# A change to a kernel

A Trainium2 kernel in raw Bass. Each change is traced through the code before it is run; then its result is given, and at the end why.

## The inputs

From the reference program:

~~~python
D_MODEL = 1024
BATCH = 1
SEQ = 1024
DEPTH = 1
N_MIXERS = 2
N_HYENA_LAYERS = (DEPTH + N_MIXERS - 1) // N_MIXERS
N_NA_LAYERS = DEPTH // N_MIXERS
GRID_W = 64
RMS_EPS = 1e-6
HY_SHORT_CONV = 3
HY_EMB_DIM = 33
HY_N_BANDS = (HY_EMB_DIM - 1) // 2
HY_FILTER_WIDTH = 64
HY_FAST_DECAY_PCT = 0.3
HY_SLOW_DECAY_PCT = 1.5
HY_DECAY_TARGET = 1e-2
NA_HEADS = 16
NA_HEAD_DIM = D_MODEL // NA_HEADS
NA_KH = 8
NA_KW = 16
FFN_HIDDEN = -(-8 * D_MODEL // (3 * 256)) * 256
CTX_LEN = 256
GLA_HEADS = 4
GLA_DK = 128
GLA_DV = 256
GLA_KW = GLA_HEADS * GLA_DK
GLA_VW = GLA_HEADS * GLA_DV
GATE_RANK = 16
GATE_NORM = 16.0
CHUNK = 64
ROPE_BASE = 10000.0
POOL_WINDOWS = (2, 4, 8, 16)
POOL_GROUPS = 4
POOL_W = D_MODEL
POOL_GW = POOL_W // POOL_GROUPS
EPS = 1e-6
IN_SPLITS = (GLA_KW, GLA_KW, GLA_VW, GLA_VW, GATE_RANK, GATE_RANK, POOL_W, POOL_W, D_MODEL, D_MODEL)
D_IN = 2 * GLA_KW + 2 * GLA_VW + 2 * GATE_RANK + 2 * POOL_W + 2 * D_MODEL
_drawn_inputs = setup_inputs
def setup_inputs(seed=0):
    out = dict(first_inputs(seed))
    for name, value in second_inputs(seed + 1).items():
        if name != "x":
            out[name + "_2"] = value
    return out
def setup_inputs(seed=0):
    import zlib
    import numpy as np
    out = dict(_drawn_inputs(seed))
    spreads = {}
    factors = {'norm_mix': 2.866,
     'norm_ffn': 10.955,
     'norm_final': 7.892,
     'hy_b_in': 3.208,
     'hy_conv_b': 3.071,
     'hy_f_b1': 8.0,
     'hy_f_b2': 8.0,
     'hy_f_b3': 8.0,
     'hy_f_freq': 8.0,
     'hy_decay': 3.054,
     'b_mod_2': 4.713,
     'hy_b_out': 8.0,
     'ctx_2': 3.375,
     'gla_norm_g_2': 5.334,
     'pool_scale_2': 5.01}
    for name, (base, spread) in spreads.items():
        noise = np.random.default_rng([zlib.crc32(name.encode()), seed]).standard_normal(out[name].shape)
        drawn = base * np.exp(spread * noise) if base else spread * noise
        out[name] = __import__('jax').numpy.asarray(drawn.astype(out[name].dtype))
    for name, factor in factors.items():
        out[name] = (out[name] * factor).astype(out[name].dtype)
    return out
~~~

## The kernel

This version passes the check below. Parts that the changes do not touch are left out, as marked.

~~~python
from contextlib import ExitStack
import numpy as np
import concourse.bass as bass
from concourse import mybir
F32 = mybir.dt.float32
F32R = mybir.dt.float32r
ACT = mybir.ActivationFunctionType
ALU = mybir.AluOpType
ds = bass.ds
P = 128
D = 1024
T = 1024
KT = D // P
# ... lines 14 to 29 left out
PAD = 8
# ... lines 31 to 59 left out
PAIRS = N2 // 2
# ... lines 61 to 69 left out
ZPANELS = range(4, 16)
def tap_values_of(n):
    return range(2 * (n - 6), 2 * (n - 5)) if 6 <= n < 14 else ()
# ... lines 73 to 75 left out
for _n in ZPANELS:
    ZTAP += [("panel", _n)] + [("value", _m) for _m in tap_values_of(_n)] + [("spread", _m) for _m in tap_spreads_of(_n)]
def ztap_aux(*job):
    return len([j for j in ZTAP[:ZTAP.index(job)] if j[0] != "panel"]) + 1
PHASES = [("mlp0", 1, 0), ("zin0", 1, 1), ("zin1", 1, 1), ("norm1", 1, 0), ("zin2", 1, 1), ("mlp1", 1, 0),
          ("zin3", 1, 1), ("mlp2", 1, 0), ("ztap", len(ZTAP), len(ZPANELS)), ("sfwd", len(SFWD), X0_SFWD),
          ("spec", 0, 0), ("inv", len(INV), 0), ("wout", 8, 8), ("first", 1, 1), ("norm2", 1, 0), ("second", 3, 3)]
# ... lines 83 to 94 left out
def item(kind, j, i=0):
    return RING.index((kind, j, i))
Q_JUMP = item("f", S_END - 1)
# ... lines 98 to 110 left out
TS = T // 2
J0, N0, A0 = {}, {}, {}
# ... lines 113 to 122 left out
assert N0["wout"] % 2 == 0
# ... lines 124 to 136 left out
    def wait(self, but=0):
        self.eng.wait_ge(self.sem, self.base + (self.n - but))
    def link(self, ins):
        self.do(ins)
        self.wait()
# ... lines 142 to 146 left out
def program(nc, d, out):
    ctx = ExitStack()
    with ctx:
# ... lines 150 to 161 left out
        RA = RH + 65536
        RX = RA + 65536
        RT = RX + 32768
        assert o_small + 568 <= o_raw and RT + 18880 <= nc.sbuf_usable_end
        K = 1024
# ... lines 167 to 179 left out
        H = at("H", [P, 2, KT, T], RH, F32R)
# ... lines 181 to 194 left out
        Hf = H[:, :, :, :].bitcast(F32)
        T2h = at("T2h", [P, 2, 4, TS], RA, F32R)
        T2t = at("T2t", [P, 2, 4, TS], RA)
        T3h = at("T3h", [P, 2, 4, TS], RA + 32 * K, F32R)
        T3t = at("T3t", [P, 2, 4, TS], RA + 32 * K)
        T4h = [at("T4hi", [P, 4, TS], RA + 24 * K, F32R), at("T4lo", [P, 4, TS], RA + 56 * K, F32R)]
        T4t = at("T4t", [P, 4, TS], RA + 56 * K)
        S1w, S2w = (at(f"S{x + 1}w", [P, 4, P], RT + 4 * K + 2 * K * x) for x in range(2))
# ... lines 203 to 212 left out
        S = at("S", [P, KT, T], RA)
# ... lines 214 to 284 left out
        act_chain, dve_chain = sem("act_chain"), sem("dve_chain")
# ... lines 286 to 309 left out
        class NormSems:
            def __init__(self, tag, chain=True, split=True, tiles=True):
# ... lines 312 to 316 left out
                if split:
                    self.hi, self.lo = sem(f"hi_{tag}"), sem(f"lo_{tag}")
        n1, n2 = NormSems("mix", tiles=False), NormSems("ffn", tiles=False)
        n3, ncx, n4 = NormSems("x2"), NormSems("ctx"), NormSems("fin2", split=False)
        nf1 = NormSems("fin", chain=False, split=False)
# ... lines 322 to 334 left out
        gr_in = [(filt_in, 208), (sem("gr_in1"), 0), (sem("gr_in2"), 0)]
        bs_in = [(sem("bs_in"), 0), (s1_out[0], 16 * (N2 // 4)), (s1_out[1], 16 * (N2 // 4))]
        kf_in = [(x_in[1 + u], 16) for u in range(3)] + [(g1_out[u], 16 * (N2 // 2 + N2 // 4)) for u in range(2)]
        def landed(ring, g):
            s, b = ring[g % len(ring)]
            return s, b + 16 * (g // len(ring) + 1)
        y_out = [sem(f"y_out{u}") for u in range(3)]
        y_late = sem("y_late")
        Y_HALVES = range(GROUPS - 2, GROUPS)
        def y_stored(g):
            return y_out[g % 3], 16 * (g // 3 + 1)
        def y_rows(g):
            b = 64 * (g % 2) + 32 * (g // 8) + g // 2 % 4
            return slice(b, b + 29, 4)
        skip_made, y_made, y_hi, y_lo = sem("skip_made"), sem("y_made"), sem("y_hi"), sem("y_lo")
        xr_in = sem("xr_in")
        gx_hi, gx_lo, gx0 = n2.hi, n2.lo, KT
        lrt_made, shift_made = n1.r0, n1.var
        R3 = ROT[1]
        shift_lr = cv[:, 0:1]
        sg_made, ff_prod, ff_hi, ff_lo = (sem(x) for x in ("sg_made", "ff_prod", "ff_hi", "ff_lo"))
        q_hi, q_lo, q_done, q_sum = (arg_made, 3), (tabs_made, N2), (decay_made, N2), (hb_made, 1)
        v1_made, u_made, d_out = (tap_sum, N2), (c_made, 24), (s_made, KT)
        t_sum, t_hi, t_lo = (skip_made, KT), (y_made, KT), (sn_made, PAIRS)
        t1_sum, t1_lo = (y_hi, KT), (y_lo, KT)
        gate_part, silu_part = (n1.sq, KT), (n1.acc, KT + 2)
# ... lines 361 to 367 stand in the diff
            kind, j, i = RING[m]
            if kind == "d":
                return quarter(wraw, i)
            return {0: quarter(wraw, 0), 2: quarter(wraw, 3), 5: quarter(wraw, 1)}[i]
        def panel_of(kind, j):
            return N0[f"{kind}{j}"]
        def raw_landed(n):
            return raw_in[n % 2], 16 * (n // 2 + 1)
        def d_done(j, o):
            if ("d", j, 0) in RING:
                return past(q_done, item("d", j, o // 2) + 1) if o % 2 else past(d_out, D_OUTS[j] + o // 2 + 1)
            if o % 4 == 3:
                return panel_done, N0[f"d{j}"] + o // 4 + 1
            return past(d_out, D_OUTS[j] + o - o // 4 + 1)
        def a_tile(f):
            return 4 + f % 2 if f < S_END else f - S_END
        def gate_panel(f):
            return ("first", 0) if f == 0 else ("second", 1) if f == 1 else (f"f{f}", 0)
        def up_panel(f):
            return ("second", 0) if f == 0 else ("second", 2) if f == 1 else (f"f{f}", 1)
        x_spilled, rot_in, cx_in = sem("x_spilled"), sem("rot_in"), sem("cx_in")
        gate_abs, gate_ln, wup_in = sem("gate_abs"), sem("gate_ln"), sem("wup_in")
        dif_made, exp_made, qk_made = sem("dif_made"), sem("exp_made"), sem("qk_made")
        key_hi_used = sin_made
        kdc_made, colexp = sem("kdc_made"), sem("colexp")
        state_made, sco_made = sem("state_made"), sem("sco_made")
# ... lines 394 to 424 left out
        def heads_pe(pe, h, free, panel_mm, first=False):
# ... lines 426 to 444 left out
            for k in range(KT + lag):
                if k < KT:
# ... lines 447 to 449 left out
                    last = panel_mm(p(3), n0 % 2, H, T, 8, (n3.lo, 0) if first else None, part=range(k, k + 1))
# ... lines 451 to 558 left out
        def heads_act(act, h, ch, first=False, last=False):
# ... lines 560 to 672 left out
        def heads_dve(dve, h, ch, first=False, last=False):
# ... lines 674 to 687 left out
            ch.link(V_.tensor_tensor(TT[1][:, :], TT[1][:, :], TT[0][:, :], ALU.subtract))
# ... lines 689 to 694 left out
            ch.link(V_.tensor_tensor(TT[3][:, :], TT[3][:, :], TT[2][:, :], ALU.subtract))
# ... lines 696 to 698 left out
            ch.link(V_.tensor_tensor(TT[3][:, :], TT[3][:, :], TT[2][:, :], ALU.subtract))
# ... lines 700 to 708 left out
            ch.link(V_.tensor_tensor(BBC[:, :, :], BBC[:, :, :], KDC[:, :, :], ALU.subtract))
# ... lines 710 to 715 left out
            ch.link(V_.tensor_tensor(BBC[:, 1, :], BBC[:, 1, :], KDC[:, 1, :], ALU.subtract))
# ... lines 717 to 719 left out
            for dr, t in ((0, TT[0]), (1, TT[3])):
                ch.link(V_.tensor_tensor(by_chunk(t[:, :]), by_chunk(BB[dr][:, :]), at_col(BB[dr][:, :], mids[dr]),
                                         ALU.subtract))
                V_.tensor_scalar(t[:, :], t[:, :], CLAMP, -CLAMP, ALU.min, ALU.max).then_inc(dif_made, 1)
            for dr in range(2):
                ch.do(V_.tensor_tensor(by_chunk(KDC[:, dr, :]), by_chunk(BBC[:, dr, :]), at_col(BBC[:, dr, :], mids[dr]),
                                       ALU.subtract))
            ch.wait()
            V_.tensor_scalar(KDC[:, :, :], KDC[:, :, :], CLAMP, -CLAMP, ALU.min, ALU.max).then_inc(dif_made, 1)
            for dr in range(2):
                ch.do(V_.tensor_tensor(dcol[dr][:, 0:8], BB[dr][:, ends[dr]::CH], BB[dr][:, mids[dr]::CH], ALU.subtract))
                i_ = V_.tensor_tensor(dcol[dr][:, 8:10], BBC[:, dr, ends[dr]::CH], BBC[:, dr, mids[dr]::CH], ALU.subtract)
# ... lines 732 to 811 left out
            if last:
                for q in range(2):
# ... lines 814 to 816 left out
                    V_.tensor_tensor(A[:, 1, O_ORDER[q], :], TT[q][:, :], A[:, 0, O_ORDER[q], :].bitcast(F32),
                                     ALU.subtract).then_inc(za_lo, 1)
# ... lines 819 to 833 left out
        def _(sp):
# ... lines 835 to 850 left out
            def panels(lo, hi):
                assert lo >= 2 and (hi - lo) % 2 == 0
                with sp.Fori(0, (hi - lo) // 2) as i:
                    for u in range(2):
                        n = lo + u + i * 2
                        sp.wait_ge(split_made, n - 1)
                        panel(n, (lo + u) % 2)
# ... lines 858 to 864 left out
            sp.wait_ge(n1.lo, KT)
# ... lines 866 to 902 left out
            for n in ZPANELS:
# ... lines 904 to 916 left out
            for m in range(N2):
# ... lines 918 to 924 left out
                if m == 11:
# ... lines 926 to 931 left out
                    sp.wait_ge(split_made, N0["wout"])
# ... lines 933 to 942 left out
            sp.wait_ge(panel_done, N0["wout"])
# ... lines 944 to 950 left out
            n = N0["wout"]
# ... lines 952 to 959 left out
            panels(N0["wout"] + 2, N0["second"] + 1)
# ... lines 961 to 980 left out
            def split_panels(lo, hi):
                for n in range(lo, hi):
# ... lines 983 to 991 left out
            sp.wait_ge(n2.lo, KT)
            for a in range(2):
                sp.dma_start(b12[:, a, :, :], Hf[:, a, 0:4, TS:T]).then_inc(b12_moved, 16)
            n = N0[f"f{S_FIRST}"]
            split_panels(N0["f2"], n + 2)
            def ring_panel(n, kind, j, i):
                sp.wait_ge(*past(q_lo, item(kind, j, i) + 1))
# ... lines 999 to 1077 left out
        def _(pool):
# ... lines 1079 to 1081 left out
            nc.gpsimd.tensor_tensor(wlo[:, 0, :, :], wraw[:, 0, :, :], whi[:, 0, :, :].bitcast(F32), ALU.subtract
                                    ).then_inc(split_made, 1)
            pool.wait_ge(split_made, 2)
            def pair(i, quick=False):
                for s in range(2):
# ... lines 1087 to 1092 left out
                    nc.gpsimd.tensor_tensor(wlo[:, s, :, :], wraw[:, s, :, :], whi[:, s, :, :].bitcast(F32),
                                            ALU.subtract).then_inc(split_made, 1)
            def rest(pairs_lo, pairs_hi):
                with pool.Fori(pairs_lo, pairs_hi) as i:
                    pair(i)
            rest(1, N0["wout"] // 2)
# ... lines 1099 to 1108 left out
            sub, add = ALU.subtract, ALU.add
            tt = nc.gpsimd.tensor_tensor
            def split(n):
                s = n % 2
                pool.wait_ge(*raw_landed(n))
                pool.wait_ge(panel_done, n - 1)
                nc.gpsimd.tensor_copy(whi[:, s, :, :], wraw[:, s, :, :]).then_inc(hi_made, 1)
                pool.wait_ge(hi_made, n + 1)
                tt(wlo[:, s, :, :], wraw[:, s, :, :], whi[:, s, :, :].bitcast(F32), sub).then_inc(split_made, 1)
            n_sum = 0
            def sum_(out, a, b, op):
                nonlocal n_sum
                tt(out, a, b, op).then_inc(t_sum[0], 1)
                n_sum += 1
                return n_sum
            def summed(n):
                pool.wait_ge(*past(t_sum, n))
            def moving_sums(k):
                sum_(T3t[:, 1, k, :], Hf[:, 0, k, TS:T], Hf[:, 1, k, TS:T], add)
                n = sum_(T3t[:, 0, k, :], Hf[:, 0, k + 4, TS:T], Hf[:, 1, k + 4, TS:T], add)
                sum_(T2t[:, 1, k, :], Hf[:, 0, k, 0:TS], Hf[:, 1, k, 0:TS], add)
                summed(n)
                n = sum_(T3t[:, 1, k, :], T3t[:, 0, k, :], T3t[:, 1, k, :], sub)
                sum_(T4t[:, k, :], Hf[:, 0, k + 4, 0:TS], Hf[:, 1, k + 4, 0:TS], add)
                summed(n)
                n = sum_(T2t[:, 1, k, :], T2t[:, 1, k, :], T3t[:, 1, k, :], add)
                summed(n)
                return sum_(T4t[:, k, :], T4t[:, k, :], T2t[:, 1, k, :], sub)
            def moving_low(k):
                for q, (lo, hi) in enumerate(((T3h[:, 1, k, :], T3h[:, 0, k, :]), (T2h[:, 1, k, :], T2h[:, 0, k, :]),
                                              (T4h[1][:, k, :], T4h[0][:, k, :]))):
                    pool.wait_ge(*past(t_hi, 3 * T_ORDER.index(k) + q + 1))
                    src = (T3t[:, 1, k, :], T2t[:, 1, k, :], T4t[:, k, :])[q]
                    tt(lo, src, hi.bitcast(F32), sub).then_inc(t_lo[0], 1)
            def first_sums(k):
                n = sum_(Ht[:, 1, k, TS:T], Hf[:, 0, k, TS:T], Hf[:, 1, k, TS:T], add)
                summed(n)
                n = sum_(Ht[:, 0, k, TS:T], Hf[:, 0, k, 0:TS], Hf[:, 1, k, 0:TS], add)
                summed(n)
                return sum_(Ht[:, 1, k, TS:T], Ht[:, 1, k, TS:T], Ht[:, 0, k, TS:T], sub)
            def first_low(k):
                pool.wait_ge(*past(t_hi, 12 + k + 1))
                tt(H[:, 1, k, TS:T], Ht[:, 1, k, TS:T], Hf[:, 0, k, TS:T], sub).then_inc(t_lo[0], 1)
            def weight_sums(f):
                n, q = panel_of("f", f), 4 * (f - S_FIRST)
                pool.wait_ge(*raw_landed(n + 1))
                if f > S_FIRST:
                    pool.wait_ge(*past(q_lo, item("f", f - 1, 6) + 1))
                tt(S1w[:, :, :], quarter(wraw, 2), quarter(wraw, 3), add).then_inc(q_sum[0], 1)
                pool.wait_ge(*raw_landed(n))
                pool.wait_ge(*past(q_sum, q + 1))
                tt(S2w[:, :, :], S1w[:, :, :], quarter(wraw, 0), sub).then_inc(q_sum[0], 1)
                tt(S3w[:, :, :], quarter(wraw, 0), quarter(wraw, 2), sub).then_inc(q_sum[0], 1)
            def low(m, src):
# ... lines 1163 to 1173 stand in the diff
                low(m + 3, S1w[:, :, :])
                pool.wait_ge(*past(q_sum, q + 3))
                low(m + 4, S3w[:, :, :])
                low(m + 5, raw_quarter(m + 5))
                pool.wait_ge(*past(q_sum, q + 4))
# ... lines 1179 to 1202 stand in the diff
                if f % 2 == 0:
                    m = item("d", f - 2)
                    for i in range(4):
                        low(m + i, raw_quarter(m + i))
            pool.sem_inc(hi_made, RING_PANELS)
            pool.sem_inc(split_made, RING_PANELS)
            n = N0[f"f{S_END}"]
            pool.wait_ge(*past(q_done, item("f", S_END - 1, 3) + 1))
            for k in range(4):
                pool.dma_start(H[:, :, k, TS:T], b12[:, :, k, :]).then_inc(b12_back[0], 16)
            for u in range(2):
                pool.wait_ge(*raw_landed(n + u))
                pool.wait_ge(*past(q_done, max(Q_LAST[2 * u], Q_LAST[2 * u + 1]) + 1))
                nc.gpsimd.tensor_copy(whi[:, u, :, :], wraw[:, u, :, :]).then_inc(hi_made, 1)
                pool.wait_ge(hi_made, n + u + 1)
                tt(wlo[:, u, :, :], wraw[:, u, :, :], whi[:, u, :, :].bitcast(F32), sub).then_inc(split_made, 1)
            rest(N0[f"d{S_END - 2}"] // 2, V_PANEL // 2)
            with pool.Fori(0, HEADS) as h:
                for q in range(HP // 2):
                    pair(h * (HP // 2) + (V_PANEL // 2 + q), quick=(q == 0))
            rest(V_PANEL // 2 + HEADS * HP // 2, NSPLIT // 2)
            if NSPLIT % 2:
                n = NSPLIT - 1
                pool.wait_ge(raw_in[0], (n // 2 + 1) * 16)
                pool.wait_ge(panel_done, n - 1)
                nc.gpsimd.tensor_copy(whi[:, 0, :, :], wraw[:, 0, :, :]).then_inc(hi_made, 1)
                pool.wait_ge(hi_made, n + 1)
                nc.gpsimd.tensor_tensor(wlo[:, 0, :, :], wraw[:, 0, :, :], whi[:, 0, :, :].bitcast(F32), ALU.subtract
# ... lines 1231 to 1250 left out
start=(q == 0 and w is whi and a == 0), stop=(q == nk - 1 and w is wlo))
# ... lines 1252 to 1291 left out
            project("zin0", 0, (n1.lo, 0))
# ... lines 1293 to 1452 left out
            def output(u, part=range(KT)):
                n = N0["wout"] + u
                if part[0] == 0:
                    pe.wait_ge(split_made, n + 1)
                    free("wout", u)
                last = panel_mm(ps[slot("wout", u)], n % 2, A, T, 8, (y_lo, 0), part=part)
# ... lines 1459 to 1465 left out
            project("first", 0, (n2.lo, 0))
            norm_sums("norm2", (TT[2], n2, KT + 2))
            project("second", 0)
            norm_spread("norm2", n2, nr)
# ... lines 1470 to 1489 left out
            def down(j):
                ph, ring = f"d{j}", ("d", j, 0) in RING
                for o in range(KT):
                    if ring:
                        m = item("d", j, o // 2)
# ... lines 1495 to 1512 left out
            def seven(f):
                ph, m0, q = f"f{f}", item("f", f), f - S_FIRST
# ... lines 1515 to 1569 left out
            pe.wait_ge(ncx.lo, KT)
# ... lines 1571 to 1638 left out
        def _(act):
# ... lines 1640 to 1713 left out
            for n in ZPANELS:
                o = ztap_job("panel", n)
                if n == ZPANELS[0]:
                    filter_layer(2)
                middle(evac[slot("ztap", o)], turn("ztap", o) + 1, n, (ca, cb_)[n % 2], n // 2 + 8 + 8 * (n % 2))
                if n == ZPANELS[0]:
                    for m in tap_values_of(n + 1):
# ... lines 1721 to 1723 left out
                for m in tap_values_of(n):
# ... lines 1725 to 1732 left out
                for m in tap_values_of(n + 1) if n > ZPANELS[0] else ():
# ... lines 1734 to 1816 left out
            residual_squares("wout", n2, X, "norm_ffn")
            rsqrt(n2)
            act.wait_ge(n2.rb, 1)
# ... lines 1820 to 1831 left out
            def moving_high(k, ready):
                act.wait_ge(*ready)
                for q, (hi, src) in enumerate(((T3h[:, 0, k, :], T3t[:, 1, k, :]), (T2h[:, 0, k, :], T2t[:, 1, k, :]),
                                               (T4h[0][:, k, :], T4t[:, k, :]))):
                    A_(hi, src, ACT.Copy).then_inc(t_hi[0], 1)
# ... lines 1837 to 1839 left out
            def high(m):
                kind, j, i = RING[m]
                n = panel_of(kind, j)
                if kind == "d":
                    act.wait_ge(*raw_landed(n + i // 2))
                    src = raw_quarter(m)
                elif i in (0, 2, 5):
                    act.wait_ge(*raw_landed(n + (i == 2)))
                    src = raw_quarter(m)
                else:
                    act.wait_ge(*past(q_sum, 4 * (j - S_FIRST) + {1: 2, 3: 1, 4: 3, 6: 4}[i]))
                    src = {1: S2w, 3: S1w, 4: S3w, 6: S2w}[i][:, :, :]
                if QPREV[m] is None:
                    act.wait_ge(panel_done, N0[f"d{S_FIRST - 3}"] + QSLOT[m] // 2 + 1)
                else:
                    act.wait_ge(*past(q_done, QPREV[m] + 1))
                A_(quarter(whi, QSLOT[m]), src, ACT.Copy).then_inc(q_hi[0], 1)
            def highs(lo, hi):
                for m in range(lo, min(hi, len(RING))):
                    high(m)
            def seven_act(f):
                m, q, ph = item("f", f), f - S_FIRST, f"f{f}"
                highs(m + 4, m + 5)
                act.wait_ge(*past(q_done, m + 1))
                act.wait_ge(ff_prod, f)
                A_(TT[0][:, 0:TS], ps[slot(ph, 0)][:, 0:TS], ACT.Copy).then_inc(v1_made[0], 1)
                highs(m + 5, m + 10)
                act.wait_ge(*past(gate_part, 2 * q + 1))
                A_(TT[0][:, 0:TS], TT[0][:, 0:TS], ACT.Silu).then_inc(silu_part[0], 1)
                highs(m + 10, m + 11)
# ... lines 1870 to 1883 stand in the diff
            first_high(2, past(t1_sum, 3))
            first_high(3, past(t1_sum, 4))
            ff_high(S_FIRST - 1)
            highs(1, 4)
            for f in range(S_FIRST, S_END):
                seven_act(f)
                if f % 2 == 0:
                    m = item("d", f - 2)
                    highs(m + 4, m + 8)
                    ff_high(f)
                else:
                    ff_high(f)
            act.wait_ge(crep_in, 32)
            A_(crep[:, :], crep[:, :], ACT.Silu).then_inc(silu_c, 1)
            for f in range(S_END, FTILES - 2):
                ff_silu(f)
                ff_high(f)
            act.wait_ge(cx_in, 32)
            for k in range(KT):
                square(ncx, CX[:, k, :], k, SS)
            ff_silu(FTILES - 2)
            ff_high(FTILES - 2)
            rsqrt(ncx, 2, cv, cr)
            ff_silu(FTILES - 1)
            ff_high(FTILES - 1)
            norm_hi(ncx, lambda k: HC[0][:, k, :], lambda k: mod[:, k, 1:2], SS)
# ... lines 1910 to 1945 left out
            act.wait_ge(n3.lo, KT - 1)
# ... lines 1947 to 2052 left out
        def _(dve):
# ... lines 2054 to 2075 left out
            def norm_tiles(n, phase, src, gain, hi=None, lo=None, shift=None, ring=TT, width=T):
                r = ps[slot(phase, 0)][:, 0:width]
                def low(k):
                    dve.wait_ge(n.hi, k + 1)
                    V_.scalar_tensor_tensor(out=lo(k), in0=ring[k % 2][:, :], scalar=shift(k), in1=hi(k).bitcast(F32),
                                            op0=ALU.add, op1=ALU.subtract).then_inc(n.lo, 1)
                dve.wait_ge(n.rb, 1)
                for k in range(KT):
                    if k >= 2 and hi is not None:
                        dve.wait_ge(n.lo, k - 1)
                    V_.scalar_tensor_tensor(out=src(k) if hi is None else ring[k % 2][:, :], in0=src(k),
                                            scalar=gain(k), in1=r, op0=ALU.mult, op1=ALU.mult).then_inc(n.h, 1)
                    if k and hi is not None:
                        low(k - 1)
                dve.wait_ge(n.h, KT)
                dve.sem_inc(evac[slot(phase, 0)], 1)
                if hi is not None:
                    low(KT - 1)
# ... lines 2094 to 2099 left out
            def argument_turns(l):
# ... lines 2101 to 2106 left out
                ch.link(V_.tensor_scalar(fu[:, :], fu[:, :], MAGIC, None, ALU.subtract))
# ... lines 2108 to 2112 left out
            def gained_lo(n, e, src, lo, hi, gain):
                dve.wait_ge(n.hi, e + 1)
                V_.scalar_tensor_tensor(out=lo, in0=src, scalar=gain, in1=hi.bitcast(F32), op0=ALU.mult, op1=ALU.subtract
                                        ).then_inc(n.lo, 1)
# ... lines 2117 to 2130 left out
            V_.tensor_tensor(wlo[:, 1, :, :], wraw[:, 1, :, :], whi[:, 1, :, :].bitcast(F32), ALU.subtract
# ... lines 2132 to 2154 left out
                if h:
                    V_.tensor_tensor(S[:, ds(e, 1), :].rearrange("p a t -> p (a t)"), ca[:, :], cb_[:, :],
                                     ALU.mult).then_inc(s_made, 1)
                    dve.wait_ge(s_made, e + 1)
            def first_z(n):
                ph = f"zin{n}"
                s = slot(ph, 0)
                z_tile(ps[s], evac[s], turn(ph, 0) + 1, n, n // 2 + 8 + 8 * (n % 2), (zp, zq)[n % 2])
            first_z(0)
            first_z(1)
            for h in range(2):
                s_conv(h, 0, h, (zp, zq)[h])
            first_z(2)
            argument_turns(1)
            argument_rest(1)
            first_z(3)
            for h in range(2):
                s_conv(2 + h, 1, h, (zp, zq)[h])
            ch.link(V_.memset(gacc[:, :], 0.0))
            def tap_made(m):
                o = ztap_job("value", m)
                dve.wait_ge(aux_done, A0["ztap"] + ztap_aux("value", m))
                dve.wait_ge(decay_made, m + 1)
                V_.tensor_tensor(tap[m % 4][:, :], ps[slot("ztap", o)][:, :], tap[m % 4][:, :], ALU.mult
                                 ).then_inc(evac[slot("ztap", o)], 1)
            def tap_added(m):
# ... lines 2181 to 2186 stand in the diff
                if n == ZPANELS[0]:
                    argument_turns(2)
                    argument_rest(2)
# ... lines 2190 to 2196 stand in the diff
                        o = ztap_job("spread", m)
                        dve.wait_ge(aux_done, A0["ztap"] + ztap_aux("spread", m))
                        if m:
                            dve.wait_ge(g1_out[0], 16 * (m // 2))
                        V_.tensor_copy(gsp[0][:, :], ps[slot("ztap", o)][:, :]).then_inc(evac[slot("ztap", o)], 1)
            def x0_conv(f):
                conv(f + 16, f, ca[:, :], G0[:, f, :])
            def signal_rows(i):
                for u in range(2):
                    m, o = 2 * i + u, sfwd_job("dft", i, u)
                    dve.wait_ge(aux_done, A0["sfwd"] + sfwd_aux("dft", i, u))
                    if m % 4 >= 2:
                        dve.wait_ge(g1_out[u], 16 * (N2 // 2 + m // 4))
                    elif m >= 4:
                        dve.wait_ge(s1_out[u], 16 * (m // 4))
                    V_.tensor_copy(sa[m % 4][:, :], ps[slot("sfwd", o)][:, :]).then_inc(evac[slot("sfwd", o)], 1)
            for kind, *j in SFWD:
                if kind == "panel":
                    o = sfwd_job("panel", j[0])
                    if j[0]:
                        x0_conv(j[0] - 1)
                    z_tile(ps[slot("sfwd", o)], evac[slot("sfwd", o)], turn("sfwd", o) + 1, N0["sfwd"] + j[0], j[0])
                elif kind == "norm":
                    o = sfwd_job("norm")
                    dve.wait_ge(aux_done, A0["sfwd"] + sfwd_aux("norm"))
                    V_.reciprocal(rn[:, :].rearrange("p (c e) -> p c e", c=2),
# ... lines 2223 to 2238 left out
            def y_lo_of(e):
                dve.wait_ge(y_hi, e + 1)
                V_.tensor_tensor(A[:, 1, e, :], TT[2 + e % 2][:, :], A[:, 0, e, :].bitcast(F32), ALU.subtract
# ... lines 2242 to 2244 left out
                s, y = slot("inv", o), TT[2 + e % 2]
                dve.wait_ge(skip_made, e + 1)
                if e >= 2:
                    dve.wait_ge(y_lo, e - 1)
                dve.wait_ge(aux_done, A0["inv"] + o + 1)
                V_.scalar_tensor_tensor(out=y[:, :].rearrange("p (a b) -> p a b", b=N2),
                                        in0=ps[s][:, :].rearrange("p (b a) -> p a b", a=HALF),
                                        scalar=rn[:, e:e + 1], in1=TT[e % 2][:, :].rearrange("p (a b) -> p a b", b=N2),
                                        op0=ALU.mult, op1=ALU.add).then_inc(evac[s], 1)
                dve.wait_ge(evac[s], turn("inv", o) + 1)
                V_.tensor_tensor(y[:, :], y[:, :], G0[:, e, :], ALU.mult).then_inc(y_made, 1)
                if e:
                    y_lo_of(e - 1)
            y_lo_of(KT - 1)
            dve.wait_ge(y_lo, KT)
            sum_start(n2, TT[2][:, :])
            dve.wait_ge(xr_in, 16)
            with dve.Fori(0, 2) as i:
                for u in range(4):
                    e = i * 4 + u
                    dve.wait_ge(panel_done, e + (N0["wout"] + 1))
                    x = X[:, ds(e, 1), :].rearrange("p a t -> p (a t)")
                    V_.scalar_tensor_tensor(out=x, in0=ps[slot("wout", u)][:, :], scalar=vcol("b_out", e), in1=x,
                                            op0=ALU.add, op1=ALU.add).then_inc(evac[slot("wout", u)], 1)
                    dve.wait_ge(evac[slot("wout", u)], turn("wout", u, i, 4) + 1)
                    gained_lo(n2, e, x, H[:, 1, ds(e, 1), :].rearrange("p a t -> p (a t)"),
# ... lines 2271 to 2276 stand in the diff
                gs, us = slot(ga, gu), slot(ua, uu)
                dve.wait_ge(panel_done, N0[ga] + gu + 1)
                V_.tensor_tensor(TT[0][:, :], ps[gs][:, :], TT[3][:, :], ALU.mult).then_inc(evac[gs], 1)
                dve.wait_ge(panel_done, N0[ua] + uu + 1)
                V_.tensor_tensor(TT[2][:, :], ps[us][:, :], TT[3][:, :], ALU.mult).then_inc(evac[us], 1)
                dve.wait_ge(evac[us], turn(ua, uu) + 1)
                dve.wait_ge(sg_made, f + 1)
                V_.tensor_tensor(TT[2][:, :], TT[2][:, :], TT[0][:, :], ALU.mult).then_inc(ff_prod, 1)
            def ff_low(f):
                dve.wait_ge(ff_hi, f + 1)
                V_.tensor_tensor(A[:, 1, a_tile(f), :], TT[2][:, :], A[:, 0, a_tile(f), :].bitcast(F32),
                                 ALU.subtract).then_inc(ff_lo, 1)
                dve.wait_ge(ff_lo, f + 1)
            def d_evac(j, o):
                ph = f"d{j}"
                dve.wait_ge(*d_done(j, o))
                V_.tensor_tensor(X[:, o, :], ps[slot(ph, o)][:, :], X[:, o, :], ALU.add).then_inc(evac[slot(ph, o)], 1)
            def seven_dve(f):
                ph, m, q = f"f{f}", item("f", f), f - S_FIRST
                sa_, sb_ = slot(ph, 0), slot(ph, 1)
                a, b = ps[sa_], ps[sb_]
                ca_, cb2 = slice(0, TS), slice(TS, T)
                dve.wait_ge(*past(v1_made, q + 1))
                dve.wait_ge(*past(q_done, m + 2))
                V_.tensor_tensor(TT[0][:, cb2], b[:, cb2], TT[0][:, ca_], ALU.add).then_inc(u_made[0], 1)
                if f % 2 == 0:
                    ff_low(f - 1)
                dve.wait_ge(*past(q_done, m + 5))
                dve.wait_ge(*past(u_made, 2 * q + 1))
                ch.link(V_.tensor_tensor(TT[2][:, ca_], b[:, cb2], TT[0][:, cb2], ALU.add))
                ch.link(V_.tensor_tensor(TT[0][:, cb2], a[:, cb2], TT[0][:, cb2], ALU.add))
                V_.tensor_tensor(TT[2][:, cb2], a[:, cb2], TT[2][:, ca_], ALU.add).then_inc(u_made[0], 1)
                V_.tensor_tensor(TT[2][:, ca_], b[:, ca_], TT[2][:, ca_], ALU.add).then_inc(evac[sb_], 1)
                dve.wait_ge(*past(q_done, m + 6))
                ch.link(V_.tensor_tensor(TT[0][:, ca_], a[:, ca_], TT[0][:, ca_], ALU.add))
                V_.tensor_tensor(TT[0][:, ca_], TT[0][:, ca_], TT[3][:, ca_], ALU.mult).then_inc(gate_part[0], 1)
                dve.wait_ge(evac[sb_], turn(ph, 1) + 1)
                dve.wait_ge(*past(u_made, 2 * q + 2))
                ch.link(V_.tensor_tensor(TT[2][:, :], TT[2][:, :], TT[3][:, :], ALU.mult))
                dve.wait_ge(*past(silu_part, q + 1))
                ch.link(V_.tensor_tensor(TT[2][:, ca_], TT[2][:, ca_], TT[0][:, ca_], ALU.mult))
                dve.wait_ge(*past(q_done, m + 7))
                V_.tensor_tensor(TT[0][:, cb2], a[:, cb2], TT[0][:, cb2], ALU.add).then_inc(evac[sa_], 1)
                dve.wait_ge(evac[sa_], turn(ph, 0) + 1)
                V_.tensor_tensor(TT[0][:, cb2], TT[0][:, cb2], TT[3][:, cb2], ALU.mult).then_inc(gate_part[0], 1)
                dve.wait_ge(sg_made, f + 1)
                V_.tensor_tensor(TT[2][:, cb2], TT[2][:, cb2], TT[0][:, cb2], ALU.mult).then_inc(ff_prod, 1)
            def first_sum(k):
                ch.link(V_.tensor_tensor(Ht[:, 1, k, TS:T], Hf[:, 0, k, TS:T], Hf[:, 1, k, TS:T], ALU.add))
                ch.link(V_.tensor_tensor(Ht[:, 0, k, TS:T], Hf[:, 0, k, 0:TS], Hf[:, 1, k, 0:TS], ALU.add))
                V_.tensor_tensor(Ht[:, 1, k, TS:T], Ht[:, 1, k, TS:T], Ht[:, 0, k, TS:T], ALU.subtract
                                 ).then_inc(t1_sum[0], 1)
            def first_low(k):
# ... lines 2330 to 2355 stand in the diff
                    i_ = V_.tensor_tensor_reduce(mprod[:, :], mw[f % 2][:, :], crep[:, w * D:(w + 1) * D], 1.0, 0.0,
                                                 ALU.mult, ALU.add, macc[:, f % 8, w:w + 1])
                    if w:
                        i_.then_inc(mod_used, 1)
                        dve.wait_ge(mod_used, f + 1)
                    else:
                        ch.link(i_)
                if f % 8 == 7:
                    ch.link(V_.tensor_tensor(mod[:, f - 7:f + 1, :], macc[:, :, :],
                                             vec[:, VEC["b_mod"] + f - 7:VEC["b_mod"] + f + 1].unsqueeze(2)
                                             .to_broadcast([P, 8, 2]), ALU.add))
            for f in range(2, S_FIRST):
                ff_product(f)
                if f % 2 == 0:
                    for o in range(KT):
                        d_evac(f - 2, o)
                        if f == S_FIRST - 1:
                            if o == 0:
                                dve.wait_ge(b12_moved, 64)
                                first_sum(2)
                            if o == 2:
                                first_sum(3)
                            if o == 4:
                                first_low(2)
                            if o == 5:
                                first_low(3)
                ff_low(f)
            for f in range(S_FIRST, S_END):
                seven_dve(f)
                if f % 2 == 0:
                    for o in range(KT):
                        d_evac(f - 2, o)
                    ff_low(f)
            dve.sem_inc(panel_done, RING_PANELS)
            ff_low(S_END - 1)
            dve.wait_ge(silu_c, 1)
            for f in range(S_END, FTILES - 2):
                for m in MOD_AT[f]:
                    modulation(m)
                ff_product(f)
                ff_low(f)
# ... lines 2397 to 2408 left out
            ff_product(FTILES - 2)
            ff_low(FTILES - 2)
            norm_rstd(ncx, "normc", cv[:, :], cr[:, :], cq[:, :])
            dve.sem_inc(evac[slot("normc", 0)], 1)
            ff_product(FTILES - 1)
            ff_low(FTILES - 1)
# ... lines 2415 to 2424 left out
            def gx_low(e):
                dve.wait_ge(gx_hi, gx0 + e + 1)
                V_.scalar_tensor_tensor(out=H[:, 1, e, :], in0=X[:, e, :], scalar=gfm[:, e:e + 1],
                                        in1=H[:, 0, e, :].bitcast(F32), op0=ALU.mult, op1=ALU.subtract
# ... lines 2429 to 2445 left out
            def hx(k):
                if k >= 2:
                    dve.wait_ge(n3.lo, k - 1)
                V_.scalar_tensor_tensor(out=TT[2 + k % 2][:, :], in0=X[:, k, :], scalar=gfm[:, k:k + 1],
                                        in1=R3[:, :], op0=ALU.mult, op1=ALU.mult).then_inc(n3.h, 1)
            def hx_lo(k):
                dve.wait_ge(n3.hi, k + 1)
                V_.scalar_tensor_tensor(out=H[:, 1, k, :], in0=TT[2 + k % 2][:, :], scalar=mod[:, k, 0:1],
                                        in1=H[:, 0, k, :].bitcast(F32), op0=ALU.add, op1=ALU.subtract).then_inc(n3.lo, 1)
# ... lines 2455 to 2478 left out
            for q, t in enumerate(O_ORDER):
# ... lines 2480 to 2485 left out
                V_.tensor_tensor(A[:, 1, t, :], src[:, :], A[:, 0, t, :].bitcast(F32), ALU.subtract).then_inc(za_lo, 1)
# ... lines 2487 to 2501 left out
            for g, w in enumerate(POOL_WINDOWS):
                dve.wait_ge(pool_in, 32 * (g + 1))
                for u in range(2):
# ... lines 2505 to 2512 left out
                    lo = PAD - w // 2
                    ch.link(V_.tensor_tensor(pd[u][:, :], src[:, lo:lo + T], icnt[:, :], ALU.mult))
                    V_.tensor_tensor(pd[u][:, :], pd[u][:, :], up[u][:, PAD:PAD + T], ALU.subtract).then_inc(pd_made, 1)
                    dve.wait_ge(pd_made, 2 * g + u + 1)
                for m in range(2):
# ... lines 2518 to 2523 left out
                    V_.tensor_tensor(A[:, 1, 2 * g + m, :], TT[2 + m][:, :], A[:, 0, 2 * g + m, :].bitcast(F32),
                                     ALU.subtract).then_inc(pb_lo, 1)
# ... lines 2526 to 2529 left out
            with dve.Fori(0, KT // 4) as i:
                for u in range(4):
# ... lines 2532 to 2539 left out
                    V_.tensor_tensor(H[:, 1, ds(e, 1), :].rearrange("p a t -> p (a t)"), t[:, :],
                                     H[:, 0, ds(e, 1), :].rearrange("p a t -> p (a t)").bitcast(F32), ALU.subtract
# ... lines 2542 to 2589 left out
def _constants():
# ... lines 2591 to 2606 left out
    r, n2 = np.arange(P)[:, None], np.arange(N2)[None, :]
    tok = np.where(r < HALF, N2 * r + n2, N2 * (N1 - r) - n2)
# ... lines 2609 to 2641 left out
    for g, wd in enumerate(POOL_WINDOWS):
        lo = np.clip(tt - wd // 2, 0, T - 1)
        hi = np.clip(tt + (wd - 1 - wd // 2), 0, T - 1)
        icnt[g] = 1.0 / (hi - lo + 1)
# ... lines 2646 to 2648 left out
def _layout(x):
# ... lines 2650 to 2675 left out
    def add(w, f, rows=slice(None)):
# ... lines 2677 to 2694 left out
    low = np.zeros((D, 48), np.float32)
    low[:, 0:16] = wi2[:, lr:lr + 16]
    low[:, 32:48] = wi2[:, lr + 16:lr + 32]
    out.append(panel(low))
# ... lines 2699 to 2737 left out
~~~

## The check

Each version is built for the chip and then run in the instruction-level simulator with its race detector on. The run must end, and the outputs must be finite and agree with the reference within bounds. A version can fail by a data race, a semaphore race, a deadlock, NaN or inf, wrong values, a read of memory that it has not written, or a refusal by the build. The simulator fills memory that was never written with NaN and refuses most reads of bytes that still belong to an earlier tile.

## Change 1, to the kernel above

~~~diff
--- before.py
+++ after.py
@@ -361,7 +361,7 @@
         b12_moved, b12_back = feat_in, (y_late, 16 * len(Y_HALVES))
         def past(sem_base, n):
             return sem_base[0], sem_base[1] + n
-        T_ORDER = (0, 2, 1, 3)
+        T_ORDER = (0, 2, 3, 1)
         def quarter(w, s):
             return w[:, s // 2, 4 * (s % 2):4 * (s % 2) + 4, :]
         def raw_quarter(m):
@@ -1163,11 +1163,12 @@
                 pool.wait_ge(*past(q_hi, m + 1))
                 s = QSLOT[m]
                 tt(quarter(wlo, s), src, quarter(whi, s).bitcast(F32), sub).then_inc(q_lo[0], 1)
-            def weight_quarters(f):
+            def weight_quarters(f, made=0):
                 m, q = item("f", f), 4 * (f - S_FIRST)
-                low(m, raw_quarter(m))
-                pool.wait_ge(*past(q_sum, q + 2))
-                low(m + 1, S2w[:, :, :])
+                if not made:
+                    low(m, raw_quarter(m))
+                    pool.wait_ge(*past(q_sum, q + 2))
+                    low(m + 1, S2w[:, :, :])
                 pool.wait_ge(*past(q_lo, m + 2))
                 tt(S2w[:, :, :], quarter(wraw, 1), S2w[:, :, :], sub).then_inc(q_sum[0], 1)
                 low(m + 2, raw_quarter(m + 2))
@@ -1179,24 +1180,30 @@
                 low(m + 6, S2w[:, :, :])
             s0 = S_FIRST
             n = N0["first"]
-            rest(N0["wout"] // 2, (n + 4) // 2)
+            rest(N0["wout"] // 2, (n + 2) // 2)
+            split(n + 2)
             pool.wait_ge(n2.lo, KT)
             moving_sums(2)
+            split(n + 3)
+            moving_sums(3)
             split(n + 4)
             moving_low(2)
-            split(n + 5)
-            moving_sums(3)
-            split(n + 6)
             moving_low(3)
-            split(n + 7)
+            for u in range(5, 8):
+                split(n + u)
             pool.wait_ge(panel_done, N0[f"f{s0 - 1}"] + 2)
             pool.wait_ge(b12_moved, 64)
             for k in range(2):
                 first_sums(k)
+            n, m = N0[f"f{s0}"], item("f", s0)
+            pool.wait_ge(*raw_landed(n))
+            low(m, raw_quarter(m))
             weight_sums(s0)
+            pool.wait_ge(*past(q_sum, 2))
+            low(m + 1, S2w[:, :, :])
             for k in range(2):
                 first_low(k)
-            weight_quarters(s0)
+            weight_quarters(s0, 2)
             for f in range(s0 + 1, S_END):
                 weight_sums(f)
                 weight_quarters(f)
@@ -1870,14 +1877,14 @@
                 act.wait_ge(*past(gate_part, 2 * q + 2))
                 A_(TT[0][:, TS:T], TT[0][:, TS:T], ACT.Silu).then_inc(sg_made, 1)
             moving_high(0, past(t1_sum, 1))
+            moving_high(2, past(t_sum, 7))
             ff_silu(0)
             ff_high(0)
-            moving_high(2, past(t_sum, 7))
+            moving_high(3, past(t_sum, 14))
             moving_high(1, past(t1_sum, 2))
             ff_silu(1)
             ff_high(1)
             ff_silu(2)
-            moving_high(3, past(t_sum, 14))
             high(0)
             first_high(0, past(t_sum, 14 + 3))
             first_high(1, past(t_sum, 14 + 6))
@@ -2181,6 +2188,7 @@
                 dve.wait_ge(tabs_made, m + 1)
                 V_.tensor_tensor(gacc[:, :], tabs[m % 2][:, :], gacc[:, :], ALU.add).then_inc(tap_sum, 1)
                 dve.wait_ge(tap_sum, m + 1)
+            FIRST_TAPS = [n for n in ZPANELS if tap_values_of(n)][0]
             for n in ZPANELS:
                 o = ztap_job("panel", n)
                 z_tile(ps[slot("ztap", o)], evac[slot("ztap", o)], turn("ztap", o) + 1, n, n // 2 + 8 + 8 * (n % 2))
@@ -2190,7 +2198,7 @@
                 for m in tap_values_of(n):
                     tap_made(m)
                 s_conv(n, n // 2, n % 2)
-                for m in tap_values_of(n):
+                for m in tap_values_of(n) if n > FIRST_TAPS + 1 else range(4) if n > FIRST_TAPS else ():
                     tap_added(m)
                 for m in tap_spreads_of(n):
                     if m % 2 == 0:
@@ -2271,6 +2279,16 @@
                               H[:, 0, ds(e, 1), :].rearrange("p a t -> p (a t)"), vcol("norm_ffn", e))
                     add_square(n2, e, TT[2][:, :], TT[u % 2][:, :])
             norm_rstd(n2, "norm2", nv[:, 0:8], nr[:, 0:8], nq[:, 0:8])
+            def moving_sums(k):
+                ch.link(V_.tensor_tensor(T3t[:, 1, k, :], Hf[:, 0, k, TS:T], Hf[:, 1, k, TS:T], ALU.add))
+                ch.link(V_.tensor_tensor(T3t[:, 0, k, :], Hf[:, 0, k + 4, TS:T], Hf[:, 1, k + 4, TS:T], ALU.add))
+                ch.link(V_.tensor_tensor(T2t[:, 1, k, :], Hf[:, 0, k, 0:TS], Hf[:, 1, k, 0:TS], ALU.add))
+                ch.link(V_.tensor_tensor(T3t[:, 1, k, :], T3t[:, 0, k, :], T3t[:, 1, k, :], ALU.subtract))
+                ch.link(V_.tensor_tensor(T4t[:, k, :], Hf[:, 0, k + 4, 0:TS], Hf[:, 1, k + 4, 0:TS], ALU.add))
+                ch.link(V_.tensor_tensor(T2t[:, 1, k, :], T2t[:, 1, k, :], T3t[:, 1, k, :], ALU.add))
+                V_.tensor_tensor(T4t[:, k, :], T4t[:, k, :], T2t[:, 1, k, :], ALU.subtract).then_inc(t1_sum[0], 1)
+            dve.wait_ge(n2.lo, KT)
+            moving_sums(0)
             dve.wait_ge(evac[slot("norm2", 0)], turn("norm2", 0) + 1)
             def ff_product(f):
                 (ga, gu), (ua, uu) = gate_panel(f), up_panel(f)
@@ -2330,26 +2348,19 @@
                 dve.wait_ge(*past(t_hi, 12 + k + 1))
                 V_.tensor_tensor(H[:, 1, k, TS:T], Ht[:, 1, k, TS:T], Hf[:, 0, k, TS:T], ALU.subtract
                                  ).then_inc(t1_lo[0], 1)
-            def moving_sums(k):
-                ch.link(V_.tensor_tensor(T3t[:, 1, k, :], Hf[:, 0, k, TS:T], Hf[:, 1, k, TS:T], ALU.add))
-                ch.link(V_.tensor_tensor(T3t[:, 0, k, :], Hf[:, 0, k + 4, TS:T], Hf[:, 1, k + 4, TS:T], ALU.add))
-                ch.link(V_.tensor_tensor(T2t[:, 1, k, :], Hf[:, 0, k, 0:TS], Hf[:, 1, k, 0:TS], ALU.add))
-                ch.link(V_.tensor_tensor(T3t[:, 1, k, :], T3t[:, 0, k, :], T3t[:, 1, k, :], ALU.subtract))
-                ch.link(V_.tensor_tensor(T4t[:, k, :], Hf[:, 0, k + 4, 0:TS], Hf[:, 1, k + 4, 0:TS], ALU.add))
-                ch.link(V_.tensor_tensor(T2t[:, 1, k, :], T2t[:, 1, k, :], T3t[:, 1, k, :], ALU.add))
-                V_.tensor_tensor(T4t[:, k, :], T4t[:, k, :], T2t[:, 1, k, :], ALU.subtract).then_inc(t1_sum[0], 1)
             def moving_low(k):
                 for q, (lo, src, hi) in enumerate(((T3h[:, 1, k, :], T3t[:, 1, k, :], T3h[:, 0, k, :]),
                                                    (T2h[:, 1, k, :], T2t[:, 1, k, :], T2h[:, 0, k, :]),
                                                    (T4h[1][:, k, :], T4t[:, k, :], T4h[0][:, k, :]))):
                     dve.wait_ge(*past(t_hi, 3 * T_ORDER.index(k) + q + 1))
                     V_.tensor_tensor(lo, src, hi.bitcast(F32), ALU.subtract).then_inc(t1_lo[0], 1)
-            dve.wait_ge(n2.lo, KT)
-            for f in range(2):
-                moving_sums(f)
-                ff_product(f)
-                moving_low(f)
-                ff_low(f)
+            ff_product(0)
+            moving_low(0)
+            ff_low(0)
+            moving_sums(1)
+            ff_product(1)
+            moving_low(1)
+            ff_low(1)
             def modulation(f, mw=mw, crep=crep, mprod=mprod):
                 dve.wait_ge(mod_in[f % 2], 16 * (f // 2 + 1))
                 for w in range(2):
~~~

### Trace

1. The hunks in order.
 - `T_ORDER` becomes (0,2,3,1). It indexes `t_hi` = (y_made, KT).
 - `weight_quarters` gains `made`, which skips `low(m)`, the q_sum wait and `low(m+1)`.
 - Pool: `rest` stops at (n+2)//2. `split(n+2)` and `split(n+3)` surround `moving_sums(2)`, `moving_sums(3)` follows, and then come `split(n+4)`, both `moving_low` and splits 5..7. `low(m)` goes before `weight_sums(s0)`, and `low(m+1)` before `first_low`.
 - ACT: `moving_high(2)` moves before `ff_silu(0)`, and `moving_high(3)` before `moving_high(1)`.
 - DVE taps: panel 6 adds nothing, panel 7 adds taps 0..3, later panels add their own.
 - DVE: `moving_sums(0)` moves before the `evac[slot("norm2", 0)]` wait, and the loop over f is unrolled.

2. T_ORDER counts. ACT now issues `moving_high` for k = 0, 2, 3, 1, so y_made past KT gives k=0: 1..3, k=2: 4..6, k=3: 7..9, k=1: 10..12. Waits use `3 * T_ORDER.index(k) + q + 1`: Pool k=2 waits 4..6, Pool k=3 7..9, DVE k=0 1..3, DVE k=1 10..12. All match. `first_low` waits `12 + k + 1`, still after twelve. Pool's t_lo order is still 2 then 3, and DVE's t1_lo order still 0 then 1. PE's consumption lines are left out.

3. Panel numbering on Pool. `assert N0["wout"] % 2 == 0` and eight wout panels make n = N0["first"] even, so (n+2)//2 ends `rest` at panel n+1. The splits then cover n+2, n+3, n+4, n+5, n+6, n+7, each once and in order. `split(n)` waits `hi_made >= n+1`, and the running count agrees. It also waits `panel_done, n - 1`, so panel n-2 has left the slot.

4. Does `split(n+3)` after the n2.lo wait starve anyone? n2.lo is made by DVE `gained_lo` in the wout loop, which needs only wout panels. `split(n+2)` waits panel_done n+1, the "first" panel, whose split is in `rest`. PE's first needs n2.lo, which does not depend on Pool beyond that. `split(n+3)` needs panel n+1 done, also already split. No circle there.

5. Does the early DVE `moving_sums(0)` overwrite live bytes? T2 is at RA..RA+16K, T3 at RA+32K..48K, T4 at RA+24K..32K and RA+56K..64K. If A fills RA..RA+64K (its line is left out), these are its tiles 0..3 and 6..7. A was the moving operand of `output`, and DVE reached n2.lo = KT only after `panel_done, e + (N0["wout"] + 1)` for every e, so PE has finished it. The inputs Hf[:,0] come from ACT and are covered because each low waited n2.hi; Hf[:,1] is covered by `dve.wait_ge(n2.lo, KT)`. Each chained subtraction is linked, and T3t[:,0,k] is reread after a link. It writes no TT tile; the norm2 wait still precedes `ff_product(0)`, which writes TT[0] and TT[2].

6. ff tiles: `a_tile` gives 4 or 5, at A offsets 16K..24K and 48K..56K if A is as in step 5. That is disjoint from T2, T3 and T4, so the new interleaving with `ff_high` is harmless.

7. ACT/DVE/Pool cycle check.
 - ACT `moving_high(0)` waits t1_sum 1, which DVE gives before any ff work.
 - `moving_high(2)` waits t_sum 7, from Pool after `split(n+2)`.
 - DVE `ff_product(0)` waits sg_made 1, which follows.
 - ACT `ff_high(0)` follows ff_prod.
 - `moving_high(3)` waits t_sum 14: Pool needs `split(n+3)`, not ACT.
 - `moving_high(1)` waits t1_sum 2, from DVE `moving_sums(1)`, placed before `ff_product(1)`.
 - DVE `moving_low(1)` needs t_hi 12, issued before `ff_silu(1)`.
 
 Pool `moving_low(3)` now holds back `split(n+5)`, an f2 panel. ACT up to `moving_high(3)` needs only first and second products, panels n and n+1. The circle is open.

8. Is hi written while its source is read elsewhere? `moving_high(k)` writes T3h[:,0,k], the former scratch T3t[:,0,k]. Its reader completed before the seventh sum, because `summed(n)` waits on it. The low writes are in place and wait on the matching t_hi.

9. `low(m, ...)` before `weight_sums(s0)`. It waits q_hi 1, from ACT `high(0)`, which stands before `first_high(0)` and waits raw_landed and a d0 panel. d0 weights are n+6 and n+7, split earlier. DVE's `d_evac(0, o)` up to o=3 waits on no Pool work that comes later. DVE `first_low(2)` waits ACT `first_high(2)`, behind t_sum 14+6, and Pool issues `first_sums` before `low`. This closes.

10. `low(m+1)` before Pool `first_low`: q_hi 2 comes from `highs(1, 4)`, after `first_high(3)` and `ff_high(S_FIRST - 1)`. These need, among others, t1_sum 4 and ff_prod 3. DVE gives both without Pool's `first_low`, since `ff_product(2)` precedes the d_evac loop. `high(1)` waits q_sum 2, given by `weight_sums(s0)` just before. High items 1..3 have no previous user if the four quarter slots are first used there; QPREV lines are left out, but ACT order here is unchanged. PE needs `first_low` only for the sevens, after d0.

11. Does q_lo = 1 arriving before `weight_sums` let SP overwrite wraw quarter 0? `ring_panel` waits item+1. A slot holds two quarters: slot 0 still needs quarter 1, read at i=5, and slot 1 needs quarter 3 at i=2. Both lows come after `weight_sums` in Pool's order. The i values passed are left out, but a whole-slot reload at i=0 would also have lost quarter 1 in the earlier order. The later `wait past(q_lo, m + 2)` is met by lows 0 and 1, and `low(m+1)` waited q_hi 2 before S2w is rewritten. Counts of q_sum, 1,2,3 then 4, are unchanged.

12. New read of S2w: `pool.wait_ge(*past(q_sum, 2))` precedes it, which meets the Trainium skill's GPSIMD engine reference: consecutive Pool instructions do not order different Q7 cores. `low(m)` reads wraw after `raw_landed(n)`.

13. Taps. `tap_values_of(6)` = 0,1 and (7) = 2,3, so FIRST_TAPS = 6. Panel 7 adds range(4), panel 8 adds 4,5, and panel 13 adds 14,15: sixteen additions in order, so the tap_sum counts hold. `tap[m % 4]` has four buffers and taps 0..3 are distinct. `tabs[m % 2]` has two, so ACT's tabs 2 must await tap_sum 1, now given only after `s_conv(7)`. Does `s_conv(7)` need ACT beyond that? ACT's `middle` for panel 7 stands before its value loop, and decays 2,3 were made in panel 6's last loop. Then DVE adds 0, ACT makes tab 2, DVE adds 1, ACT makes tab 3. The exact ACT wait and the SP tap lines are left out; no printed line closes a loop.

14. Operands: every moved instruction keeps its form, SBUF only on Pool. Nothing is added in space. Aliased semaphores y_hi and y_lo pass KT only after the inverse and wout waits were met, since DVE follows them in order.

15. Ranking: no fault is established. The riskiest new access is Pool's `low(m+1, S2w)` ahead of `first_low`; it is closed by the q_sum 2 wait and by ACT's `highs(1, 4)` not needing `first_low`. Next is the delayed tap sum, with its ACT waits unseen. The forecast is a pass.

Verdict before the run: it passes the check (chance of passing: 83 in 100).

### Result

The version failed with a data race.

~~~text
RaceCondition: Single-core race (core 0)
WRITE(Ht_80) without proper synchronization with prior op READ(H_63) which is DVE instruction #309, but this WRITE is only synchronized with DVE instructions through #304.
Prior Instruction I-15775 : DVE TensorTensor wait:S[ff_lo]>=1 out=[dt.float32@T3t_84_set+2560:[[4096, 128], [1, 512]]] in=[dt.float32@H_63_set+1536:[[16384, 128], [1, 512]], dt.float32@H_63_set+9728:[[16384, 128], [1, 512]]] op=AluOpType.add  update:S[dve_chain]++1
Current Instruction I-1182 :  PL TensorTensor out=[dt.float32@Ht_80_set+9728:[[16384, 128], [1, 512]]] in=[dt.float32@H_63_set+1536:[[16384, 128], [1, 512]], dt.float32@H_63_set+9728:[[16384, 128], [1, 512]]] op=AluOpType.add  update:S[skip_made]++1
~~~

## Trying a fix

The Pool write at Ht+9728 is `Ht[:, 1, 1, TS:T]` in `first_sums(1)`. DVE #309, T3t+2560, is the first add of `moving_sums(1)` and reads those bytes. Pool knows DVE only through #304, by count the last product of `ff_product(0)`. Under the old `T_ORDER`, `moving_low(3)` waited `t_hi` 12, behind ACT's `moving_high(1)` and its `t1_sum` 2 wait. With (0, 2, 3, 1) it waits only 9, so that path is lost; `b12_moved` and `panel_done` do not replace it. Pool must await `t1_sum` 2 before `first_sums`. Its producer follows the linked reads of `moving_sums(1)`, so one wait covers both halves and keeps the new order. `first_sum(2)` and `first_sum(3)` are covered by `moving_low(1)` waiting `t_hi` 12.

~~~diff
--- before.py
+++ after.py
@@ -1194,4 +1194,5 @@
             pool.wait_ge(panel_done, N0[f"f{s0 - 1}"] + 2)
             pool.wait_ge(b12_moved, 64)
+            pool.wait_ge(*past(t1_sum, 2))
             for k in range(2):
                 first_sums(k)
~~~

The wait orders every H read of `moving_sums(1)` before Pool's writes. DVE reaches that increment without `first_sums`, and Pool has issued splits through n+7, so no circle closes. Increments 3 and 4 of `t1_sum` come later on DVE, in order after the two counted. Left-out PE and SP lines may still have relied on the old `t_hi` 12 path or on the old low order, and a second race could have been hidden. A pass is likelier. Chance of passing: 82 in 100.

The patched version passed the check.

The run confirms that Pool's wait for `t1_sum` 2 removes the race; the patched version was not run on a chip. It cures the fault and keeps the change's order. It orders somewhat more than the race needs: it also holds back `first_sums(0)`, and it waits for the last six DVE instructions of `moving_sums(1)`, which read nothing that `first_sums` overwrites. The old `t_hi` 12 path gave that order too. A Pool wait for `t_hi` 12 at the same place, which was not run, would restore that path.

## Why change 1 failed

The deciding rule is the Trainium skill's, in its architecture overview: engines run in parallel, and only semaphores order them. Before the change these lines were protected at second hand, by a Pool wait meant for another tile. A chip is exposed too: if Pool ran ahead, DVE would add the sum in place of the low part. How often timing would allow this is not run.

The trace in hindsight. No step visited the write `sum_(Ht[:, 1, k, TS:T], ...)` in Pool's `first_sums` against DVE's reads `Hf[:, 1, k, TS:T]` in `moving_sums`. Step 2 went nearest: it recounted "Pool k=3 7..9" correctly and closed with "All match". It tested whether each wait covers its own tile, and assumed that the wait carried nothing else.

Step 9 named `first_sums`, but only asked about a circle of waits. Step 7 treated the same ACT order solely as a deadlock question, and step 5 checked what the DVE sums overwrite and that their inputs were made, never who later overwrites those inputs. Step 15 therefore ranked two other accesses as the riskiest and wrongly forecast a pass. Listing the old and new ACT order beside Pool's last `t_hi` wait before `first_sums` shows the loss. In the failing version, no wait of Pool printed between `moving_low(3)` and `first_sums` names `t1_sum`.

The tile k=0 has the same in-place write, but its DVE sums precede `ff_product(0)` before and after the change, so they lie within what Pool had already awaited.

To carry over. When a reordering lowers the value that a wait reaches, or moves the producer's own waits behind that value, list what the old wait implied about third engines. Then check each later access on the waiting engine against those engines' accesses to the same bytes, where either of the two is a write.
